# A change to a kernel

A Trainium2 kernel in raw Bass. Each change is traced through the code before it is run; then its result is given, and at the end why.

## The inputs

From the reference program:

~~~python
D_MODEL = 1024
BATCH = 1
SEQ = 512
DEPTH = 1
GRID_W = 64
CTX_LEN = 256
MIX_WIDTH = D_MODEL
HG_WIDTH = MIX_WIDTH // 2
HG_HEADS = 4
HG_KDIM = 128
HG_KEYS = HG_HEADS * HG_KDIM
HG_VDIM = HG_WIDTH // HG_HEADS
SC_WIDTH = MIX_WIDTH - HG_WIDTH
CONV_W = 3
CHUNK = 32
N_EXPERTS = 16
EC_CAPACITY = 2
EXPERT_DFF = 2 * D_MODEL
N_MOD = 6
EPS = 1e-6
IN_COLS = 3 * HG_KEYS + 2 * HG_WIDTH + 3 * SC_WIDTH
PLE_DIM = 256
NSA_HEADS = 8
NSA_GROUPS = 2
NSA_HPG = NSA_HEADS // NSA_GROUPS
HEAD_DIM = 64
CMP_LEN = 32
CMP_STRIDE = 16
CMP_HIDDEN = 256
SEL_LEN = 64
SEL_TOP = 16
WINDOW = 512
Q_BLOCK = 128
FORCE_SCORE = 1e4
CONV_CH = 512
CONV_WIDTH = 31
D_FF = 2816
FFN_CONV_WIDTH = 3
NEG = -1e30
NSA_Q = NSA_HEADS * HEAD_DIM
NSA_KV = 3 * 2 * NSA_GROUPS * HEAD_DIM
NSA_GATE = 3 * NSA_HEADS
CONV_IN = 2 * CONV_CH
MERGE = 2 * D_MODEL
N_IN = NSA_Q + NSA_KV + NSA_GATE + CONV_IN + MERGE
_drawn_inputs = setup_inputs
def setup_inputs(seed=0):
    out = dict(first_inputs(seed))
    for name, value in second_inputs(seed + 1).items():
        if name != "x":
            out[name + "_2"] = value
    return out
def setup_inputs(seed=0):
    import zlib
    import numpy as np
    out = dict(_drawn_inputs(seed))
    spreads = {}
    factors = {'ctx': 7.592,
     'c_ctx': 8.0,
     'norm_mix': 4.583,
     'norm_ffn': 7.118,
     'hg_norm': 8.0,
     'g_mix_2': 2.791,
     'cmp_pos_k_2': 24.063,
     'cmp_pos_v_2': 22.939,
     'conv_b_2': 4.027,
     'conv_ln_g_2': 2.899,
     'conv_ln_b_2': 8.0,
     'b_conv_out_2': 4.956,
     'ffn_conv_b_2': 4.112,
     'g_ple_2': 27.463}
    for name, (base, spread) in spreads.items():
        noise = np.random.default_rng([zlib.crc32(name.encode()), seed]).standard_normal(out[name].shape)
        drawn = base * np.exp(spread * noise) if base else spread * noise
        out[name] = jnp.asarray(drawn.astype(out[name].dtype))
    for name, factor in factors.items():
        out[name] = (out[name] * factor).astype(out[name].dtype)
    return out
~~~

## The kernel

This version passes the check below. Parts that the changes do not touch are left out, as marked.

~~~python
from contextlib import ExitStack
import concourse.bass as bass
from concourse import mybir
F32 = mybir.dt.float32
F32R = mybir.dt.float32r
I32 = mybir.dt.int32
ALU = mybir.AluOpType
ACT = mybir.ActivationFunctionType
AX = mybir.AxisListType
P = 128
T = 512
D = 1024
# ... lines 13 to 17 left out
SEMS = (
# ... lines 19 to 23 left out
    "a_mix", "v_mix", "xt", "sq", "sqs", "wsq", "a_route", "v_route", "pe_back", "xt_back", "v_gather", "a_up", "v_up", "hT", "ys",
# ... lines 25 to 33 left out
def build_program(nc, I, out):
    ctx = ExitStack()
    with ctx:
        s = {n: ctx.enter_context(nc.semaphore("s_" + n)) for n in DMA_SEMS + SEMS}
        at, bank_of, count = {}, {}, {}
        def up(ins, name, *key):
            ins.then_inc(s[name], 1)
            count[name] = at[(name, *key)] = at[name] = count.get(name, 0) + 1
        def so_far(name):
            return count.get(name, 0)
        def val(name, *key):
            return at.get((name, *key) if key else name, 1) if counting else at[(name, *key) if key else name]
# ... lines 46 to 53 left out
        ctx.enter_context(nc.sbuf_tensor("gap", [P, 16], F32))
        low, high = lay("low", 0, M, F32), lay("high", M, NW - M, F32)
        banks = [ctx.enter_context(nc.psum_tensor(f"bank{i}", [P, 512], F32)) for i in range(8)]
# ... lines 57 to 130 left out
        osb, osq = gE, v3(mem(2048, M + 2048), 4)
# ... lines 132 to 175 left out
        last, ssq, red = small[:, 118:122], small[:, 122:138], small[:, 138:142]
# ... lines 177 to 303 left out
        ZF, VI, ZB, QC, GC, GATEC, VC_, GATEB, WO = range(9)
# ... lines 305 to 347 left out
        def v_divide(v, c, pieces=range(4)):
            for i in pieces:
                z = quarter(c, i)
                v.wait_ge(s["hi"], val("hi", c, i))
                up(v.tensor_tensor(low_part(c)[:, z], whole(c)[:, z], high_part(c)[:, z].bitcast(F32), ALU.subtract),
                   "lo_v", c, i)
# ... lines 354 to 369 left out
        def sync(sp):
# ... lines 371 to 430 left out
            for n in (0, 1, 2, 15, *range(3, 15), *range(16, NBLK)):
# ... lines 432 to 440 left out
                if n == 15:
                    sp.wait_ge(s["v_mix"], val("v_mix", "on", 3))
# ... lines 443 to 504 left out
        def freed(c):
            fixed = {ZF: ("pe_proj", "cgate", 0, 1), VI: ("pe_proj", "vctx", 1), ZB: ("pe_proj", "sigb", 3),
                     QC: ("pe_proj", "q", 3), GC: ("pe_proj", "gtok", 3), GATEC: ("pe_fill", "c", 3),
# ... lines 508 to 520 left out
        def tensor(pe):
            turn = {"order": list(range(8)), "i": 0}
            free, ready = {}, set()
            def after(b):
                if b in free:
                    pe.wait_ge(s[free[b][0]], val(*free[b]))
            def take(key, *reader):
# ... lines 528 to 530 left out
                free[b], bank_of[key] = reader, b
                return banks[b]
            def claim(b, key, *reader):
                after(b)
                free[b], bank_of[key] = reader, b
                return banks[b]
# ... lines 537 to 668 left out
                    o = take(("cf", t, half), "a_proj", "cf", t, half)
                    up(turn_blocks(o, [ctok[:, t, 512 * half + 128 * j:512 * half + 128 * j + 128] for j in range(4)]),
                       "pe_proj", "cf", t, half)
            pe.wait_ge(s["rows"], 16 * len(rows1))
            o = take(("pt2",), "v_pre", "pt2")
            up(turn_blocks(o, [stage[:, i, :] for i in range(1, 5)]), "pe_pre", "pt2")
            turn["order"], turn["i"] = [4, 5, 6, 7], 0
            for t in range(4):
                o = take(("vtok", t), "a_proj", "vtok", t)
                up(project_tokens(o, VI, t, UH, UL), "pe_proj", "vtok", t)
                if t == 1:
                    ctx_gate(ZF, 0)
            for t in range(2):
                o = take(("vctx", t), "a_proj", "vctx", t)
                up(project_tokens(o, VI, t, HCH, HCL), "pe_proj", "vctx", t)
            ctx_state(0)
            ctx_gate(ZB, 1)
            for h in range(4):
                o = take(("sigb", h), "a_proj", "sigb", h)
                up(project(o[:, :], ZB, h, UH, UL), "pe_proj", "sigb", h)
            ctx_state(1)
            for h in range(4):
                o = take(("q", h), "a_proj", "q", h)
                up(project(o[:, :], QC, h, UH, UL), "pe_proj", "q", h)
            for t in range(4):
                o = take(("gtok", t), "a_proj", "gtok", t)
                up(project_tokens(o, GC, t, UH, UL), "pe_proj", "gtok", t)
            def ada_rows():
                pe.wait_ge(s["consts"], val("consts", "ones256"))
                pe.wait_ge(s["acc"], val("acc", 31))
                for b in range(2):
                    o = claim(b, ("adaR", b), "adaR", b)
                    part = acc[:, 2048 * b:2048 * b + 2048].rearrange("p (j g m) -> p g j m", j=4, g=4)
                    for g in range(4):
                        ins = pe.matmul(v3(o[32 * g:32 * g + 32, :], 4), ones256[:, 0:32], part[:, g], start=True, stop=True)
                    up(ins, "pe_ada", "rows", b)
            def ada_rest():
                o = claim(3, ("adaR",), "adaT", "rest")
                for b in range(2):
                    pe.wait_ge(s["adaR"], val("adaR", b))
                    for j in range(4):
                        n = 32 * b + 8 * j
                        ins = pe.matmul(o[:, n:n + 8].rearrange("p (g r) -> p g r", r=2), adarows[b][:, 128 * j:128 * j + 128],
                                        ident[:, 0:P:32].unsqueeze(2).to_broadcast([P, 4, 2]), start=True, stop=True)
                up(ins, "pe_ada", "rest")
            def conv(which, j):
                c, reader = VC_, ("v_fill", "u", j)
                o = take(("cv", which, j), *reader)
                up(project(o[:, :], c, j, UH, UL), "pe_fill", which, j)
            def conv_half(which, j, half):
                c, reader = (GATEB, ("v_fill", "yb", j)) if which == "b" else (GATEC, ("a_fill", "c", j))
                if half == 0:
                    claim(6, ("cv", which, j), *reader)
                ins = project(banks[6][:, :], c, j, UH, UL, ks=range(4 * half, 4 * half + 4))
                if half:
                    up(ins, "pe_fill", which, j)
            def gla(d):
                K = gK[d]
                pe.wait_ge(s["v_gla"], val("v_gla", "gates", d))
                for t in range(4):
                    o = take(("kt", d, t), "a_gla" if t % 2 else "v_gla", "kt", d, t)
                    up(turn_blocks(o, [K[:, h, 128 * t:128 * t + 128] for h in range(4)]), "pe_gla", "kt", d, t)
                if d == 0:
                    ada_rest()
                def scored(t):
                    o = take(("sc", d, t), "v_gla", "sc", d, t)
                    z = slice(128 * t, 128 * t + 128)
                    for h in range(4):
                        ins = pe.matmul(o[:, 128 * h:128 * h + 128], gE[:, h, z], gD[:, h, z], start=True, stop=True)
                    up(ins, "pe_scores", d, t)
                scored(0)
                for t in range(4):
                    if t < 3:
# ... lines 742 to 748 stand in the diff
                                        vtok[:, t, 128 * h:128 * h + 128], start=d == 0 and h == 0, stop=False,
                                        skip_group_check=True)
                    up(ins, "pe_gla", "o", d, t)
                def scan_products(i):
                    os_ = [(n_, take(("kv", d, n_), "state", d, n_)) for n_ in (i, i + 1) if n_ < 15]
                    if i == 0:
                        pe.wait_ge(s["v_gla"], val("v_gla", "kt", d, 2))
                        pe.wait_ge(s["a_gla"], val("a_gla", "kt", d, 3))
                    for h in range(4):
                        for n_, o in os_:
                            t, c = divmod(15 - n_ if d else n_, 4)
                            pp = slice(32 * c, 32 * c + 32)
                            ins = pe.matmul(o[:, 128 * h:128 * h + 128], gB[pp, t, 128 * h:128 * h + 128],
                                            vtok[pp, t, 128 * h:128 * h + 128], start=True, stop=True)
                    up(ins, "pe_scan", d, i)
                def from_states(q):
                    pe.wait_ge(s["state"], val("state", d, 4 * q + 2))
                    if q == 0:
                        pe.wait_ge(s["v_proj"], val("v_proj", "s0", d))
                    for h in range(4):
                        for i in range(4 * q, 4 * q + 4):
                            n = 15 - i if d else i
                            t, c = divmod(n, 4)
                            prev = Sring[:, (i - 1) % 7, h, :] if i else S0[:, d, h, :]
                            ins = pe.matmul(banks[t][32 * c:32 * c + 32, 128 * h:128 * h + 128],
                                            gD[:, h, 32 * n:32 * n + 32], prev, start=False, stop=False,
                                            skip_group_check=True)
                    up(ins, "pe_inter", d, q)
                turn["order"], turn["i"] = [4, 5, 7], 0
                for i in range(8):
                    scan_products(2 * i)
                    conv_half("b" if d else "c", i // 2, i % 2)
                    if i in (2, 4, 6, 7):
                        from_states((i - 1) // 2)
                turn["order"], turn["i"] = [4, 5, 6, 7], 0
            ada_rows()
            gla(0)
            for j in range(4):
                conv("v", j)
            gla(1)
            mixh = [MH[:, k, :] for k in range(4)] + YH
            mixl = [ML[:, k, :] for k in range(4)] + [YL[:, k, :] for k in range(4)]
            def wout(c, os_, js, ks, first, last_, *ready_key):
                wh, wl = tiles(c, 8)
                for k in ks:
                    weights(c, k, 8)
                    if k >= 4:
                        pe.wait_ge(s["g_y"], val("g_y", k - 4))
                    else:
                        pe.wait_ge(s["v_mix"], val("v_mix", "ml", 3))
                    for o, j in zip(os_, js):
                        z = slice(128 * j, 128 * j + 128)
                        ins = three(o[:, :], wh[:, k, z], wl[:, k, z], mixh[k], mixl[k], k == first, k == last_)
                return ins
            def square_sum(g, *reader):
                o = take(("st", g), *reader)
                pe.wait_ge(s["sqs"], val("sqs", g, 7))
                up(pe.matmul(o[:, :], onesD, SUMMED[g], start=True, stop=True), "pe_sq", g, 7, 0)
            res = [take(("res", j), "xt", "res", j) for j in range(4)]
            wout(WO, res, range(4), range(4, 8), 4, 3)
            turn["order"] = [0, 1, 2, 3]
            for t in range(4):
                o = take(("mix", t), "v_mix", "ml", t)
                pe.wait_ge(s["v_mix"], val("v_mix", "on", t))
                up(turn_blocks(o, [osb[:, t, 128 * h:128 * h + 128] for h in range(4)]), "pe_mix", "o", t)
            for t in range(4):
                pe.wait_ge(s[f"x{t // 2}"], 32)
                for half in range(2):
                    o = take(("xr", t, half), "a_mix", "xr", t, half)
                    up(turn_blocks(o, [xres[:, t, 512 * half + 128 * j:512 * half + 128 * j + 128] for j in range(4)]),
                       "pe_mix", "xr", t, half)
            for j in range(4):
                up(wout(WO, [res[j]], [j], range(4), 4, 3), "pe_mix", "res", j)
# ... lines 822 to 856 left out
            def keep_busy(n):
                for _ in range(n):
                    pe.matmul(banks[spare][:, 0:256], ident, ones256, start=True, stop=True)
            def token_rows(t, half, js=range(4)):
                if js[0] == 0:
                    take(("h2", t, half), "a_route", "h2", t, half)
                o = banks[bank_of["h2", t, half]]
# ... lines 864 to 927 left out
            def expert_up(p, kind, k, *between):
# ... lines 929 to 933 left out
                for r in range(2):
                    pe.wait_ge(s["v_gather"], val("v_gather", "xs", p, 2 * k + r))
                    for fc in range(4):
                        o = banks[4 * kind + fc]
# ... lines 938 to 1184 left out
            def compressed_values(i):
# ... lines 1186 to 1188 left out
                for g in range(2):
                    ins = pe.matmul(banks[i % 2][64 * g:64 * g + 64, :], VC[32 * i:32 * i + 32, g, :],
# ... lines 1191 to 1193 left out
            def values(un):
                i, br = un // 2, un % 2
                Tb, ob = PTr[un % 2], (un // 2) % 2
                if br == 0:
                    after(ob)
                    free[ob] = ("ol", i)
                elif i:
                    compressed_values(i)
                for kt in range(4):
                    n = min(kt, 2)
                    reader = "turned_v" if n == 1 else "turned_a"
                    for g in range(2):
                        pe.wait_ge(s[reader], val(reader, un, g, n))
                        ins = pe.matmul(banks[ob][64 * g:64 * g + 64, 128 * kt:512], VS[:, br, kt, 64 * g:64 * g + 64],
# ... lines 1208 to 1324 left out
        def scalar(a):
            def bank(*key):
                return banks[bank_of[key]] if key in bank_of else banks[0]
# ... lines 1328 to 1336 left out
            def square(g, d, ready_key, which=0, gain=1.0):
# ... lines 1338 to 1343 left out
                up(a.activation(bufs[k % 2], XT[:, d, :], ACT.Square, scale=gain), "sq", g, d, which)
# ... lines 1345 to 1352 left out
            for i in range(4):
                if i % 2 == 0:
                    a.wait_ge(s[f"x{i // 2}"], 16)
                up(a.activation(xn[:, i, :], xtok[:, i, :], ACT.Square, accum_out=ss[:, i:i + 1]), "a_pre", "sqx", i)
# ... lines 1357 to 1381 left out
            for i in range(2):
                if i:
                    a.wait_ge(s["a_pre"], val("a_pre", "sqc", 0))
                up(a.activation(xn[:, 3, :], ctok[:, i, :], ACT.Square, accum_out=ss[:, 4 + i:5 + i]), "a_pre", "sqc", i)
# ... lines 1386 to 1420 left out
                if d:
                    a.wait_ge(s["pe_scores"], val("pe_scores", 0, 3))
                    a.wait_ge(s["state"], val("state", 0, 14))
                a.activation(dec, gB.rearrange("p h (n c) -> p h n c", c=32)[:, :, :, 0 if d else 31], ACT.Exp)
                up(a.activation(gE, gB, ACT.Exp, scale=-1.0), "a_gla", "e", d)
                if d:
                    a.wait_ge(s["pe_inter"], val("pe_inter", 0, 3))
                up(a.activation(gD, gB, ACT.Exp), "a_gla", "d", d)
            def tokens(d):
                for t in (1, 3):
                    a.wait_ge(s["pe_gla"], val("pe_gla", "kt", d, t))
                    up(copy(gB[:, t, :], bank("kt", d, t)[:, :]), "a_gla", "kt", d, t)
            a.wait_ge(s["pe_proj"], val("pe_proj", "zf"))
            for h in range(4):
                up(a.activation(gA[:, h, :], bank("sig", h)[:, :], ACT.Sigmoid), "a_proj", "sig", h)
            for t in range(2):
                for half in range(2):
                    a.wait_ge(s["pe_proj"], val("pe_proj", "cf", t, half))
                    up(copy(CF[:, 4 * half:4 * half + 4, 128 * t:128 * t + 128], v3(bank("cf", t, half)[:, :], 4)),
                       "a_proj", "cf", t, half)
            a.wait_ge(s["v_proj"], val("v_proj", "hcm"))
            up(copy(HCH, CF), "a_proj", "hch")
            for t in range(4):
                a.wait_ge(s["pe_proj"], val("pe_proj", "vtok", t))
                up(copy(vtok[:, t, :], bank("vtok", t)[:, :]), "a_proj", "vtok", t)
                if t == 1:
                    ctx_gate(0)
            a_divide(a, ZB)
            for t in range(2):
                a.wait_ge(s["pe_proj"], val("pe_proj", "vctx", t))
                up(copy(vctx[:, t, :], bank("vctx", t)[:, :]), "a_proj", "vctx", t)
            ctx_gate(1)
            for h in range(4):
                a.wait_ge(s["pe_proj"], val("pe_proj", "sigb", h))
                a.wait_ge(s["acc"], val("acc", 21))
                up(a.activation(U[:, h, :], bank("sigb", h)[:, :], ACT.Sigmoid), "a_proj", "sigb", h)
                if h == 0:
                    a_divide(a, QC)
            for h in range(4):
                a.wait_ge(s["pe_proj"], val("pe_proj", "q", h))
                up(copy(qT[:, h, :], bank("q", h)[:, :]), "a_proj", "q", h)
                if h == 1:
                    a_divide(a, GC)
            gates(0)
            for t in range(4):
                a.wait_ge(s["pe_proj"], val("pe_proj", "gtok", t))
                up(a.activation(gtok[:, t, :], bank("gtok", t)[:, :], ACT.Silu), "a_proj", "gtok", t)
                if t == 1:
                    a_divide(a, GATEC)
            for b in range(2):
                a.wait_ge(s["pe_ada"], val("pe_ada", "rows", b))
                up(copy(adarows[b], bank("adaR", b)[:, :]), "adaR", b)
            tokens(0)
            for j in range(4):
                a.wait_ge(s["pe_fill"], val("pe_fill", "c", j))
                up(copy(u[:, j, :], bank("cv", "c", j)[:, :]), "a_fill", "c", j)
                if j < 2:
                    a_divide(a, VC_, [2 * j, 2 * j + 1])
            gates(1)
            a_divide(a, GATEB)
            for j in range(2):
                a.wait_ge(s["v_fill"], val("v_fill", "u", j))
                up(a.activation(ymix[:, j, :], u[:, j, :], ACT.Copy, scale=col["conv_w"][:, 4 + j:5 + j]), "a_fill", "y0", j)
            tokens(1)
            for j in range(2, 4):
                a.wait_ge(s["v_fill"], val("v_fill", "u", j))
                up(a.activation(ymix[:, j, :], u[:, j, :], ACT.Copy, scale=col["conv_w"][:, 4 + j:5 + j]), "a_fill", "y0", j)
            for j in range(4):
                a.wait_ge(s["v_fill"], val("v_fill", "yb", j))
                if j < 3:
                    a.wait_ge(s["v_fill"], val("v_fill", "y2", j + 1))
                up(copy(YH[j], ymix[:, j, :]), "a_fill", "yh", j)
                if j < 2:
# ... lines 1494 to 1505 stand in the diff
                z = slice(128 * t, 128 * t + 128)
                a.wait_ge(s["pe_mix"], val("pe_mix", "o", t))
                up(copy(MH[:, :, z], v3(bank("mix", t)[:, :], 4)), "a_mix", "mh", t)
            for t in range(4):
                for half in range(2):
                    a.wait_ge(s["pe_mix"], val("pe_mix", "xr", t, half))
                    up(copy(XT[:, 4 * half:4 * half + 4, 128 * t:128 * t + 128], v3(bank("xr", t, half)[:, :], 4)),
                       "a_mix", "xr", t, half)
            a_divide(a, WO + 1)
            for d in range(8):
                square(1, d, ("res", d))
            a.activation(small[:, 592:593], epst, ACT.Sqrt)
            a.wait_ge(s["pe_route"], val("pe_route", "aff"))
            up(a.activation(roott, v3(bank("aff")[:, 0:256], 4)[:, :, 32], ACT.Sqrt, bias=epst), "a_route", "root")
            a.activation(small[:, 593:594], epst, ACT.Exp)
            a.wait_ge(s["v_route"], val("v_route", "affs"))
            up(a.activation(flat(aff), flat(aff), ACT.Exp), "a_route", "affe")
            for t in range(4):
                for half in range(2):
                    a.wait_ge(s["pe_route"], val("pe_route", "h2", t, half))
                    up(a.activation(H2[:, t, 512 * half:512 * half + 512], bank("h2", t, half)[:, :], ACT.Copy,
                                    scale=rtok[:, t:t + 1]), "a_route", "h2", t, half)
            def ple_kept(n):
                t, h = divmod(n, 2)
                a.wait_ge(s["pe_ple"], val("pe_ple", "e", n))
                up(copy(E[:, t, 512 * h:512 * h + 512], bank("e", n)[:, :]), "a_ple", "e", n)
            for p in range(8):
                a.wait_ge(s["pe_up"], val("pe_up", p, 0, 3))
                if p:
                    a.wait_ge(s["v_up"], val("v_up", p - 1, 3))
                for fc in range(4):
                    up(a.activation(stm[:, fc, :], bank("up", p, 0, fc)[:, :], ACT.Silu), "a_up", p, fc)
                if p == 3:
                    for n in range(4):
                        ple_kept(n)
                if p:
                    a.wait_ge(s["pe_down"], val("pe_down", p - 1, 3))
                if p == 1:
                    for j in range(8):
                        a.wait_ge(s["pe_back"], val("pe_back", j))
                        up(copy(XT[:, j, :], bank("back", j)[:, :]), "xt_back", j)
                for fc in range(4):
                    a.wait_ge(s["pe_up"], val("pe_up", "h", p, fc))
                    up(copy(flat(hT[:, 4 * fc:4 * fc + 4, :]), bank("hT", p, fc)[:, :]), "hT", p, fc)
                if p == 2:
                    for j in range(2):
                        a.wait_ge(s["pe_ple"], val("pe_ple", "pt", j))
                        up(copy(ptokT[:, j, :], bank("pt", j)[:, :]), "a_ple", "pt", j)
                if p == 3:
                    for n in range(4, 7):
                        ple_kept(n)
                a.wait_ge(s["pe_down"], val("pe_down", p, 3))
                if p:
                    a.wait_ge(s["pe_comb"], val("pe_comb", p - 1, 7))
                if p == 7:
                    up(copy(ys[:, 0:128], bank("y", p, 0)[:, 0:128]), "ys", p, "first")
                    up(copy(ys[:, 128:512], bank("y", p, 0)[:, 128:512]), "ys", p, 0)
                    continue
                for f in range(2):
                    up(copy(ys[:, 512 * f:512 * f + 512], bank("y", p, f)[:, :]), "ys", p, f)
                if p == 3:
                    ple_kept(7)
            a_divide(a, CG, [0])
            for d in range(8):
                a.wait_ge(s["xt"], val("xt", "moe", 7, d))
                a.wait_ge(s["v_fin1"], val("v_fin1", "gain"))
                up(a.activation(U2H[:, d, :], XT[:, d, :], ACT.Copy, scale=gain12[:, d:d + 1]), "u2h", 1, d)
                square(2, d, ("moe", 7, d))
                if d < 3:
                    a_divide(a, CG, [d + 1])
            a.activation(small[:, 592:593], epst, ACT.Ln)
            a_divide(a, CV)
            a.wait_ge(s["pe_sq"], val("pe_sq", 2, 7, 0))
# ... lines 1579 to 1625 left out
            def high_output(i):
# ... lines 1627 to 1629 left out
                up(copy(OH[:, i, :], banks[i % 2][:, :]), "oh", i)
# ... lines 1631 to 1681 left out
            for d in range(8):
# ... lines 1683 to 1686 left out
                if d == 3:
                    for j in range(4):
                        a.wait_ge(s["v_mrg"], val("v_mrg", "xc", j))
                        up(a.activation(csq[:, j, :], CO[:, j, :], ACT.Square), "a_mrg", "csq", j)
# ... lines 1691 to 1771 left out
            def squares(t, h):
# ... lines 1773 to 1775 left out
                up(a.activation(spent[t % 2], Y[:, t, 512 * h:512 * h + 512], ACT.Square, accum_out=ssf[:, t, h:h + 1]),
# ... lines 1777 to 1798 left out
        def vector(v):
            def bank(*key):
                return banks[bank_of[key]] if key in bank_of else banks[0]
# ... lines 1802 to 1829 left out
            for t in range(4):
                if t == 3:
                    ada_bias(ada_order[0])
                    v_divide(v, ZF, [0])
# ... lines 1834 to 1856 left out
            v_divide(v, ZF, [1])
# ... lines 1858 to 1860 left out
            v_divide(v, ZF, [2])
# ... lines 1862 to 1869 left out
            v_divide(v, ZF, [3])
# ... lines 1871 to 1888 left out
            up(v.tensor_tensor(lb, lb0, lbm, ALU.mult), "v_pre", "lb0")
            own_wait("v_pre")
            up(v.tensor_scalar(oml, lb, -1.0, 1.0, ALU.mult, ALU.add), "v_pre", "lb1")
            own_wait("v_pre")
            up(v.tensor_scalar(noml, oml, -1.0, None, ALU.mult), "v_pre", "lb")
            def ctx_gate(d):
                v.wait_ge(s["a_proj"], val("a_proj", "cln", d, 3))
                for h in range(4):
                    _, o_, n_ = gate_scalars(d, h)
                    x_ = cB[:, h, ::-1] if d else cB[:, h, :]
                    v.tensor_tensor_scan(x_, ones256, x_, 0.0, ALU.mult, ALU.add)
                    up(v.tensor_scalar(cA[:, h, :], cA[:, h, :], n_, o_, ALU.mult, ALU.add), "v_proj", "ck1", d, h)
                own_wait("v_proj")
                up(v.tensor_copy(last, cB[:, :, 0 if d else 255]), "v_proj", "last", d)
                v.wait_ge(s["a_proj"], val("a_proj", "cexp", d, 3))
                up(v.tensor_tensor(cA, cA, cB, ALU.mult), "v_proj", "kc", d)
            def ctx_state(d):
                for t in range(2):
                    v.wait_ge(s["pe_proj"], val("pe_proj", "ck", d, t))
                    up(v.tensor_copy(cK[:, t, :], bank("ck", d, t)[:, :]), "v_proj", "ck", d, t)
                v.wait_ge(s["pe_proj"], val("pe_proj", "s0", d))
                up(v.tensor_copy(S0[:, d, :, :].rearrange("p h v -> p (h v)"), bank("s0", d)[:, :]), "v_proj", "s0", d)
            def ada_sums(n0, n1):
                for n in range(n0, n1):
                    k, q = divmod(n, 4)
                    i, filled = ada_slot(n)
                    o = acc[:, 1024 * q:1024 * q + 1024]
                    v.wait_ge(s[f"g{i}"], 16 * filled + 16)
                    if k == 0:
                        v.wait_ge(s["a_pre"], val("a_pre", "cp"))
                        ins = v.tensor_scalar(o, ada_in[i], CP[:, k, 0:1], None, ALU.mult)
                    else:
                        v.wait_ge(s["acc"], val("acc", n - 4))
                        ins = v.scalar_tensor_tensor(out=o, in0=ada_in[i], scalar=CP[:, k, 0:1], in1=o, op0=ALU.mult, op1=ALU.add)
                    up(ins, "acc", n)
            def gates(d):
                K = gK[d]
                v.wait_ge(s["a_gla"], val("a_gla", "ln", d, 3))
                for h in range(4):
                    _, o_, n_ = gate_scalars(d, h)
                    x_ = gB[:, h, ::-1] if d else gB[:, h, :]
                    v.tensor_tensor_scan(x_, resets, x_, 0.0, ALU.mult, ALU.add)
                    ins = v.tensor_scalar(K[:, h, :], K[:, h, :], n_, o_, ALU.mult, ALU.add)
                up(ins, "v_gla", "k", d)
                if d:
                    gated(0)
                v.wait_ge(s["a_gla"], val("a_gla", "e", d))
                up(v.tensor_tensor(gE, gE, K, ALU.mult), "v_gla", "ek", d)
                v.wait_ge(s["a_gla"], val("a_gla", "d", d))
                v.wait_ge(s["a_proj"], val("a_proj", "q", 3))
                v.tensor_tensor(gD, gD, qT, ALU.mult)
                db = dec.rearrange("p h n -> p (h n)").unsqueeze(2).to_broadcast([P, 64, 32])
                v.wait_ge(s["v_gla"], val("v_gla", "ek", d))
                up(v.tensor_tensor(K.rearrange("p h (n c) -> p (h n) c", c=32), gE.rearrange("p h (n c) -> p (h n) c", c=32),
                                   db, ALU.mult), "v_gla", "gates", d)
            v_divide(v, VI)
            v.wait_ge(s["pe_pre"], val("pe_pre", "pt2"))
            up(v.tensor_copy(flat(PT[:, 1:5, :]), bank("pt2")[:, :]), "v_pre", "pt2")
            v.wait_ge(s["consts"], val("consts", "all"))
            v.wait_ge(s["a_proj"], val("a_proj", "cf", 1, 1))
            for d in range(8):
                ins = v.tensor_scalar(CF[:, d, :], CF[:, d, :], mod[:, 1, d:d + 1], adaT[:, d, 1:2], ALU.mult, ALU.add)
            up(ins, "v_proj", "hcm")
            v.wait_ge(s["a_proj"], val("a_proj", "hch"))
            up(v.tensor_tensor(HCL, CF, HCH.bitcast(F32), ALU.subtract), "v_proj", "hc")
            ada_sums(0, 12)
            ctx_gate(0)
            v_divide(v, ZB)
            ctx_state(0)
            ada_sums(12, 22)
            ctx_gate(1)
            v_divide(v, QC)
            ctx_state(1)
# ... lines 1962 to 1974 stand in the diff
                v.wait_ge(s["a_fill"], val("a_fill", "c", j))
                up(v.tensor_tensor(u[:, j, :], bank("cv", "v", j)[:, :], u[:, j, :], ALU.mult), "v_fill", "u", j)
            def convolved(j):
                y, x_ = (z.rearrange("p (r c) -> p r c", c=64) for z in (ymix[:, j, :], u[:, j, :]))
                v.wait_ge(s["v_fill"], val("v_fill", "u", j))
                v.wait_ge(s["a_fill"], val("a_fill", "y0", j))
                up(v.scalar_tensor_tensor(out=y[:, :, 1:64], in0=x_[:, :, 0:63], scalar=cw[:, j:j + 1], in1=y[:, :, 1:64],
                                          op0=ALU.mult, op1=ALU.add), "v_fill", "y1", j)
                v.wait_ge(s["v_fill"], val("v_fill", "y1", j))
                up(v.scalar_tensor_tensor(out=y[:, :, 0:63], in0=x_[:, :, 1:64], scalar=cw[:, 8 + j:9 + j], in1=y[:, :, 0:63],
                                          op0=ALU.mult, op1=ALU.add), "v_fill", "y2", j)
            def gla(d):
                for t in (0, 2):
                    v.wait_ge(s["pe_gla"], val("pe_gla", "kt", d, t))
                    up(v.tensor_copy(gB[:, t, :], bank("kt", d, t)[:, :]), "v_gla", "kt", d, t)
                if d == 0:
                    v.wait_ge(s["pe_ada"], val("pe_ada", "rest"))
                    up(v.tensor_tensor(adaT[:, 16:48, :], bank("adaR")[:, 0:64].rearrange("p (t r) -> p t r", r=2),
                                       col["b_ada"][:, 16:48].unsqueeze(2).to_broadcast([P, 32, 2]), ALU.add), "adaT", "rest")
                if d:
                    v.wait_ge(s["pe_gla"], val("pe_gla", "o", 0, 3))
                for i in range(2):
                    up(v.memset(scT[i], 0.0), "v_gla", "sc0", d, i)
                mk = blkmask[d].bitcast(I32).unsqueeze(1).to_broadcast([P, 4, 128])
                own_wait("v_gla")
                for t in range(4):
                    v.wait_ge(s["pe_scores"], val("pe_scores", d, t))
                    if t > 1:
                        v.wait_ge(s["pe_gla"], val("pe_gla", "o", d, t - 2))
# ... lines 2004 to 2010 stand in the diff
                        prev = Sring[:, (i - 1) % 7, :, :] if i else S0[:, d, :, :]
                        if i:
                            v.wait_ge(s["state"], val("state", d, i - 1))
                        if i > 6:
                            v.wait_ge(s["pe_inter"], val("pe_inter", d, (i - 6) // 4))
                        elif d:
                            v.wait_ge(s["pe_inter"], val("pe_inter", 0, 3))
                        v.wait_ge(s["pe_scan"], val("pe_scan", d, i - i % 2))
                        for h in range(4):
                            ins = v.scalar_tensor_tensor(out=Sring[:, i % 7, h, :], in0=prev[:, h, :], scalar=dec[:, h, n:n + 1],
                                                         in1=bank("kv", d, i)[:, 128 * h:128 * h + 128], op0=ALU.mult,
                                                         op1=ALU.add)
# ... lines 2023 to 2035 stand in the diff
            gates(1)
            for j in range(1, 4):
                gated(j)
# ... lines 2039 to 2045 stand in the diff
            v.wait_ge(s["a_mix"], val("a_mix", "ssq"))
            up(v.reciprocal(ssq, ssq), "v_mix", "rs")
            own_wait("v_mix")
            for t in range(4):
                o4 = v3(osb[:, t, :], 4)
                up(v.tensor_tensor(o4, o4, ssq[:, 4 * t:4 * t + 4].unsqueeze(2).to_broadcast([P, 4, 128]), ALU.mult),
                   "v_mix", "os", t)
                own_wait("v_mix")
                up(v.tensor_tensor(osb[:, t, :], osb[:, t, :], gtok[:, t, :], ALU.mult), "v_mix", "on", t)
            for t in range(4):
                z = slice(128 * t, 128 * t + 128)
                v.wait_ge(s["a_mix"], val("a_mix", "mh", t))
                up(v.tensor_tensor(ML[:, :, z], v3(bank("mix", t)[:, :], 4), MH[:, :, z].bitcast(F32), ALU.subtract),
                   "v_mix", "ml", t)
            v_divide(v, WO + 1)
            v.wait_ge(s["a_mix"], val("a_mix", "xr", 3, 1))
            v.wait_ge(s["adaT"], val("adaT", "rest"))
            v.memset(flat(WRm), 0.0)
            up(v.tensor_copy(msrc[:, 8:16], adaT[:, 24:32, 0]), "v_route", "shift")
            up(v.scalar_tensor_tensor(out=msrc[:, 0:8], in0=adaT[:, 32:40, 0], scalar=1.0, in1=col["norm_ffn"],
                                      op0=ALU.add, op1=ALU.mult), "v_route", "msrc")
            v.wait_ge(s["v_route"], val("v_route", "msrc"))
            up(v.tensor_tensor(WRm[:, :, 0:16], WR, msrc[:, 0:8].unsqueeze(2).to_broadcast([P, 8, 16]), ALU.mult),
               "v_route", "wrm")
            for d in range(8):
                if d == 4:
                    v.wait_ge(s["pe_route"], val("pe_route", "brow"))
                    up(v.tensor_copy(brow, bank("brow")[:, 0:16]), "v_route", "brow")
                    v.wait_ge(s["pe_route"], val("pe_route", "mt"))
                    up(v.tensor_copy(mT, bank("mt")[0:16, 0:128]), "v_route", "mT")
                if d == 5:
                    v.wait_ge(s["pe_route"], val("pe_route", "mp"))
                    for h in range(2):
                        z = slice(64 * h, 64 * h + 64)
                        ins = v.tensor_copy(mperm[z, :].rearrange("p (v k r) -> p v k r", v=2, k=4),
                                            bank("mp")[z, 0:32].rearrange("p (r v k h) -> p v k r h", r=2, v=2, k=4)[:, :, :, :, h])
                    up(ins, "v_route", "mp")
                v.wait_ge(s["pe_mix"], val("pe_mix", "res", d))
                up(v.scalar_tensor_tensor(out=XT[:, d, :], in0=bank("res", d)[:, :], scalar=adaT[:, 16 + d, 0:1],
                                          in1=XT[:, d, :], op0=ALU.mult, op1=ALU.add), "xt", "res", d)
            v.wait_ge(s["pe_sq"], val("pe_sq", 1, 7, 0))
            up(v.tensor_copy(sums, bank("st", 1)[0:64, :]), "v_route", "lg")
            v.wait_ge(s["pe_route"], val("pe_route", "aff"))
            turned = v3(bank("aff")[:, 0:256], 4)
            v.wait_ge(s["a_route"], val("a_route", "root"))
            up(v.reciprocal(rtok, roott), "v_route", "rtok")
            own_wait("v_route")
            up(v.tensor_tensor(aff, turned[:, :, 0:16], rtok.unsqueeze(2).to_broadcast([P, 4, 16]), ALU.mult),
               "v_route", "affl")
            own_wait("v_route")
            up(v.tensor_tensor(aff, aff, brow.unsqueeze(1).to_broadcast([P, 4, 16]), ALU.add), "v_route", "affb")
            rb = red.unsqueeze(2).to_broadcast([P, 4, 16])
            own_wait("v_route")
            up(v.tensor_reduce(red, aff, AX.X, ALU.max), "v_route", "mx")
            own_wait("v_route")
            up(v.tensor_tensor(aff, aff, rb, ALU.subtract), "v_route", "affs")
            v.wait_ge(s["a_route"], val("a_route", "affe"))
            up(v.tensor_reduce(red, aff, AX.X, ALU.add), "v_route", "sm")
            own_wait("v_route")
            up(v.reciprocal(red, red), "v_route", "rs")
            own_wait("v_route")
            up(v.tensor_tensor(aff, aff, rb, ALU.mult), "v_route", "affn")
            v.wait_ge(s["pe_route"], val("pe_route", "affT"))
            up(v.tensor_copy(wk[0], bank("affT")[0:16, :]), "v_route", "affT")
            for r in range(8):
                o8 = top[:, 8 * r:8 * r + 8]
                own_wait("v_route")
                up(v.max(o8, wk[r % 2]), "v_route", "max", r)
                own_wait("v_route")
                up(v.match_replace(out=wk[1 - r % 2], in_to_replace=o8, in_values=wk[r % 2], imm_value=-1.0), "v_route", "rep", r)
            own_wait("v_route")
            up(v.tensor_scalar(wk[0], wk[0], 0.0, None, ALU.is_lt), "v_route", "hit")
            own_wait("v_route")
            up(v.tensor_tensor_scan(wk[1], ones256[0:16, 0:1].to_broadcast([16, T]), wk[0], 0.0, ALU.mult, ALU.add), "v_route", "place")
            v.wait_ge(s["pe_route"], val("pe_route", "hit"))
# ... lines 2121 to 2187 left out
                    up(v.tensor_tensor(o, bank("up", p, 1, fc).rearrange("a (p k) -> a p k", k=4),
                                       stm[:, fc, :].rearrange("a (p k) -> a p k", k=4), ALU.mult), "v_up", p, fc)
# ... lines 2190 to 2223 left out
            for d in range(1, 8):
# ... lines 2225 to 2228 left out
                if d in (1, 3, 5):
                    v_divide(v, CG, [d // 2 + 1])
# ... lines 2231 to 2244 left out
            v_divide(v, CV)
# ... lines 2246 to 2269 left out
            for j in range(4):
# ... lines 2271 to 2278 left out
                if j == 1:
                    v_divide(v, KV)
# ... lines 2281 to 2295 left out
            v_divide(v, KVG)
# ... lines 2297 to 2307 left out
            v_divide(v, Q2)
# ... lines 2309 to 2364 left out
            def low_output(i):
                v.wait_ge(s["oh"], val("oh", i))
                up(v.tensor_tensor(OL[:, i, :], banks[i % 2][:, :], OH[:, i, :].bitcast(F32), ALU.subtract), "ol", i)
# ... lines 2368 to 2377 left out
            for un in range(8):
# ... lines 2379 to 2385 left out
                if un > 3:
                    v_divide(v, WO2, [un - 4])
# ... lines 2388 to 2426 left out
            v_divide(v, GA1)
            conv_taps(13)
            for d in range(8):
                v.wait_ge(s["a_mrg"], val("a_mrg", "ga", d))
                up(v.tensor_tensor(YAo[:, d, :], YAo[:, d, :], ytmp[d % 2], ALU.mult), "v_mrg", "ga", d)
                if d in (1, 5):
                    v_divide(v, GA1 + 1 if d == 1 else GB1)
# ... lines 2434 to 2439 left out
            v_divide(v, GB1 + 1)
# ... lines 2441 to 2455 left out
            v_divide(v, CO2)
# ... lines 2457 to 2461 left out
            for d in range(8):
# ... lines 2463 to 2469 left out
                if d in (1, 2, 3, 4):
                    v_divide(v, WO3, [d - 1])
            merged_rest(7)
            v_divide(v, WO3 + 1)
# ... lines 2474 to 2477 left out
            for d in range(8):
# ... lines 2479 to 2485 left out
                if d == 4:
                    v_divide(v, UP, [0, 1])
                    gained(3, 4, col["g_ffn"])
                    v_divide(v, UP, [2, 3])
# ... lines 2490 to 2493 left out
            v_divide(v, UP + 1)
# ... lines 2495 to 2512 left out
            for t in range(22):
# ... lines 2514 to 2526 left out
                if t > 1 and t % 2 == 0:
                    v_divide(v, UP + t // 2 + 1)
            for n in range(44):
# ... lines 2530 to 2536 left out
                for i, (k0, nk) in enumerate(KD):
                    if kk - k0 == nk // 2:
                        v_divide(v, DN + 3 * h + i + 1)
# ... lines 2540 to 2547 left out
            v_divide(v, PG + 1)
# ... lines 2549 to 2682 left out
~~~

## The check

Each version is built for the chip and then run in the instruction-level simulator with its race detector on. The run must end, and the outputs must be finite and agree with the reference within bounds. A version can fail by a data race, a semaphore race, a deadlock, NaN or inf, wrong values, a read of memory that it has not written, or a refusal by the build. The simulator fills memory that was never written with NaN and refuses most reads of bytes that still belong to an earlier tile.

## Change 1, to the kernel above

~~~diff
--- before.py
+++ after.py
@@ -742,7 +742,7 @@
                         scored(t + 1)
                     if d == 0:
                         after(t)
-                        free[t] = ("v_mix" if t % 2 else "a_mix", "osb", t)
+                        free[t] = ("a_mix", "osb", t) if t % 2 else ("v_mix", "ssq", t)
                     pe.wait_ge(s["v_gla"], val("v_gla", "sc", d, t))
                     for h in range(4):
                         ins = pe.matmul(banks[t][:, 128 * h:128 * h + 128], scT[t % 2][:, 128 * h:128 * h + 128],
@@ -1494,12 +1494,9 @@
                     a_divide(a, WO, [2 * j, 2 * j + 1])
             a.wait_ge(s["pe_inter"], val("pe_inter", 1, 3))
             for t in range(4):
-                if t % 2 == 0:
+                up(a.activation(osq[:, t, :], banks[t][:, :], ACT.Square), "a_mix", "osq", t)
+                if t % 2:
                     up(copy(osb[:, t, :], banks[t][:, :]), "a_mix", "osb", t)
-                    a.wait_ge(s["a_mix"], val("a_mix", "osb", t))
-                else:
-                    a.wait_ge(s["v_mix"], val("v_mix", "osb", t))
-                up(a.activation(osq[:, t, :], osb[:, t, :], ACT.Square), "a_mix", "osq", t)
             a.wait_ge(s["v_mix"], val("v_mix", "ssq", 3))
             up(a.activation(ssq, ssq, ACT.Sqrt, bias=epst, scale=1.0 / 128), "a_mix", "ssq")
             for t in range(4):
@@ -1962,13 +1959,12 @@
             ada_sums(22, 32)
             v_divide(v, GC)
             gates(0)
+            v_divide(v, GATEC)
             grow = gainrow.unsqueeze(1).to_broadcast([P, 4, 128])
             v.wait_ge(s["small"], 64)
-            for t in range(4):
+            def gate_gain(t):
                 v.wait_ge(s["a_proj"], val("a_proj", "gtok", t))
                 up(v.tensor_tensor(v3(gtok[:, t, :], 4), v3(gtok[:, t, :], 4), grow, ALU.mult), "v_proj", "gtok", t)
-                if t == 1:
-                    v_divide(v, GATEC)
             cw = col["conv_w"]
             def gated(j):
                 v.wait_ge(s["pe_fill"], val("pe_fill", "v", j))
@@ -2004,7 +2000,6 @@
                     up(v.copy_predicated(v3(scT[t % 2], 4), mk, v3(bank("sc", d, t)[:, :], 4)), "v_gla", "sc", d, t)
                 if d:
                     v_divide(v, GATEB)
-                    convolved(0)
                 for i in range(16):
                     n = 15 - i if d else i
                     if i < 15:
@@ -2023,13 +2018,15 @@
                         up(ins, "state", d, i)
                     if d == 0 and i in (4, 6, 8, 10):
                         v_divide(v, VC_, [i // 2 - 2])
+                    if d == 0 and i in (5, 7, 9, 11):
+                        gate_gain((i - 5) // 2)
                     if d and i in (3, 7, 11, 15):
                         j = i // 4
                         v.wait_ge(s["pe_fill"], val("pe_fill", "b", j))
                         v.wait_ge(s["v_fill"], val("v_fill", "y2", j))
                         up(v.tensor_tensor(ymix[:, j, :], bank("cv", "b", j)[:, :], ymix[:, j, :], ALU.mult), "v_fill", "yb", j)
-                    if d and i in (1, 3, 6):
-                        convolved({1: 1, 3: 2, 6: 3}[i])
+                    if d and i in (1, 3, 6, 9):
+                        convolved({1: 0, 3: 1, 6: 2, 9: 3}[i])
                     if d and i in (5, 7, 9, 11):
                         v_divide(v, WO, [(i - 5) // 2])
             gla(0)
@@ -2039,7 +2036,7 @@
             gla(1)
             v.wait_ge(s["pe_inter"], val("pe_inter", 1, 3))
             for t in range(4):
-                if t % 2:
+                if t % 2 == 0:
                     up(v.tensor_copy(osb[:, t, :], banks[t][:, :]), "v_mix", "osb", t)
                 v.wait_ge(s["a_mix"], val("a_mix", "osq", t))
                 up(v.tensor_reduce(ssq[:, 4 * t:4 * t + 4], v3(osq[:, t, :], 4), AX.X, ALU.add), "v_mix", "ssq", t)
~~~

### Trace

1. The diff, hunk by hunk.
- Hunk 1 (TensorE): the reader recorded in `free[t]` for banks 0 to 3 becomes `("a_mix","osb",t)` for odd t and `("v_mix","ssq",t)` for even t.
- Hunk 2 (ScalarE): `osq[:, t, :]` is squared straight from `banks[t]` for every t. The `osb` copy moves to odd t. The two waits on "osb" are removed.
- Hunk 3 (VectorE): `v_divide(v, GATEC)` moves ahead of the `small` wait. The `gtok` gain loop becomes `gate_gain(t)`.
- Hunk 4: `convolved(0)` is removed from before the scan loop.
- Hunk 5: `gate_gain(0..3)` runs at d = 0, i = 5, 7, 9, 11. `convolved(0..3)` runs at d = 1, i = 1, 3, 6, 9.
- Hunk 6: the VectorE copy `banks[t]` to `osb` moves to even t.

2. Hunks 2 and 6 together: who reads banks 0 to 3. Both engines start from the same wait, `wait_ge(s["pe_inter"], val("pe_inter", 1, 3))`, and neither waits on the other before its loop.
- ScalarE: t = 0 squares bank 0. t = 1 squares bank 1 and copies bank 1. t = 2 squares bank 2. t = 3 squares and copies bank 3. The loop now holds no wait.
- VectorE: t = 0 runs `tensor_copy(osb[:, 0, :], banks[0][:, :])`, then waits for "osq" 0 and reduces. t = 1 waits for "osq" 1 and reduces. t = 2 copies bank 2, then waits for "osq" 2. t = 3 waits for "osq" 3 and reduces.

3. Does anything separate the two reads of bank 0? The ScalarE Square of `banks[0][:, :]` is the first instruction after its `pe_inter` wait. The VectorE copy of `banks[0][:, :]` is the first instruction after its own. The wait `v.wait_ge(s["a_mix"], val("a_mix", "osq", t))` stands after the copy, so it orders the reduce only. The removed `a.wait_ge(s["v_mix"], val("v_mix", "osb", t))` has no counterpart. Both accesses cover all 128 partitions and all 512 columns, so every quadrant of bank 0 is shared. The Trainium skill, "PSUM — Partial Sum Buffer", states that two different engines on one bank and quadrant at once raise a collision error, a ScalarE read against a VectorE read included, and that colliding readers mostly get wrong data. In the passing code each bank had one reader: ScalarE for even t, VectorE for odd t, with the Square taken from `osb` in SBUF. Bank 0 now has two unordered readers released by the same increment.

4. The same question for the other banks. The VectorE copy of bank 2 follows only the wait for "osq" 1. The ScalarE Square of bank 2 follows "osq" 1 and "osb" 1 on its queue with no wait. The two can overlap, which is a second conflict of the same kind. Banks 1 and 3 are read by ScalarE alone.

5. Hunk 1: is the bank released only after its last reader? After `turn["order"] = [0, 1, 2, 3]`, `take(("mix", t), ...)` reuses these banks. The middle lines of `take` are left out. Its form matches `claim`, which calls `after(b)`.
- Even t: the "ssq" t increment comes from the reduce, which follows the wait for "osq" t and is queued behind the VectorE copy of the bank. It covers both readers.
- Odd t: "osb" t is the second ScalarE read, queued behind the Square.
- The keys ("a_mix","osb",1), ("a_mix","osb",3), ("v_mix","ssq",0) and ("v_mix","ssq",2) are all produced, so `val` finds them.
The release is sound, and it does nothing for the read against read in step 3.

6. The writes to `osb` before its in-place scaling "os".
- Odd t is written by ScalarE. The last such copy, "osb" 3, is queued ahead of the Sqrt "a_mix" "ssq", and VectorE waits on `val("a_mix", "ssq")` before the reciprocal. That counter value includes both copies.
- Even t is written by VectorE. `own_wait("v_mix")` after "rs" stands between those copies and "os".
- `osb` is `gE`, last read by the d = 1 scores. Both writers wait on "pe_inter" (1, 3), which TensorE issues after those matmuls.
- `osq` is now written directly after the `pe_inter` wait, with no "osb" wait ahead of it. What else occupies `mem(2048, M + 2048)` is in lines left out.
`osb` is ordered on both engines.

7. Hunks 4 and 5, `convolved` against "yb". At i = 1, `convolved(0)` runs. At i = 3, j = 0 waits for "y2" 0, already issued at i = 1, and `convolved(1)` follows. At i = 6, `convolved(2)` runs. At i = 7, j = 1 needs "y2" 1 from i = 3. At i = 9, `convolved(3)` runs. At i = 11, j = 2 needs "y2" 2 from i = 6. At i = 15, j = 3 needs "y2" 3 from i = 9. No wait on `v_fill` points forward on its own queue.

8. Is there a cycle through ScalarE? `convolved(j)` needs "y0" j, which needs "u" j and, for j = 2 and 3, `tokens(1)`. All of these come before the d = 1 scan. The "yh" j copy waits for "yb" j and "y2" j + 1. "yh" 0 is met at i = 3, and `a_divide(a, WO, [0, 1])` follows it. VectorE's `v_divide(v, WO, [0])` at i = 5 is therefore served. "yh" 1 needs "yb" 1 (i = 7) and "y2" 2 (i = 6), after which pieces 2 and 3 are divided. VectorE asks for them at i = 9 and 11. At i = 9 `convolved(3)` comes first and needs nothing new. The chain runs forward throughout.

9. Hunk 3 and `gate_gain`.
- `v_divide(v, GATEC)` waits on "hi" from `a_divide(a, GATEC)`, issued after the Silu "gtok" 1. That Silu depends on GC being divided, which VectorE does earlier. The old position waited on the same events.
- `gate_gain(t)` keeps its wait on "a_proj" "gtok" t and follows the `small` wait.
- The product is read at "on", many own waits later.
- The "gtok" increments of `v_proj` now come later. The printed waits on `v_proj`, such as "s0" d, use counts recorded before them, and only VectorE increments that semaphore.
- A wait on ("v_proj","gtok") is not among the printed lines.
These moves close without a fault.

10. Legality. An activation reading fp32 PSUM and writing SBUF is allowed on ScalarE, and the VectorE copy has one PSUM input. No space is added.

11. Weighing. The schedule moves in hunks 3 to 5 close, the bank release closes, and no deadlock or unwritten read appears. One fault remains. ScalarE's Square and VectorE's copy read bank 0 with nothing ordering them on any schedule, and bank 2 repeats this two trips later. With the race detector on, the run should stop at bank 0 with a PSUM bank conflict. A pass would need the detector to ignore two reads of one bank.

Verdict before the run: it fails with a data race (chance of passing: 8 in 100).

### Result

The version failed with a data race.

~~~text
PsumBankConflict: PSUM bank conflict (core 0): Activation READ(bank0) and the earlier DVE READ(bank0) both use PSUM bank 0, partitions 0-31, and nothing orders them: the earlier instruction is DVE instruction #333 and engine Activation is only synchronized with DVE instructions through #332.
Prior Instruction I-2885 : DVE TensorCopy wait:S[s_pe_inter]>=8 out=[dt.float32@f_30976_2048_set:[[2048, 128], [1, 512]]] in=[dt.float32@bank0_set:[[512, 128], [1, 512]]]  update:S[s_v_mix]++1
Current Instruction I-974 : ACT Activation wait:S[s_pe_inter]>=8 out=[dt.float32@high_set+2048:[[28288, 128], [1, 512]]] in=[dt.float32@bank0_set:[[512, 128], [1, 512]], 0, 1, 0] func=ActivationFunctionType.Square  update:S[s_a_mix]++1
~~~

## Trying a fix

Step 3 found this fault: DVE TensorCopy #333 and ScalarE's Square both read bank0 on `s_pe_inter` >= 8 alone. Step 4's bank 2 has the same slip. The copy must follow "osq" t, so VectorE's existing wait moves above it, mending both banks.

~~~diff
--- before.py
+++ after.py
@@ -2037,7 +2037,7 @@
             v.wait_ge(s["pe_inter"], val("pe_inter", 1, 3))
             for t in range(4):
+                v.wait_ge(s["a_mix"], val("a_mix", "osq", t))
                 if t % 2 == 0:
                     up(v.tensor_copy(osb[:, t, :], banks[t][:, :]), "v_mix", "osb", t)
-                v.wait_ge(s["a_mix"], val("a_mix", "osq", t))
                 up(v.tensor_reduce(ssq[:, 4 * t:4 * t + 4], v3(osq[:, t, :], 4), AX.X, ALU.add), "v_mix", "ssq", t)
             v.wait_ge(s["a_mix"], val("a_mix", "ssq"))
~~~

Each VectorE copy of banks 0 and 2 now follows the completed Square, and ScalarE's loop waits on nothing from VectorE, so no cycle arises. Counts are unchanged, and "ssq" t still covers both readers for TensorE. The message shows Activation synchronized through DVE #332, directly before the old copy, so the early `osq` writes look ordered too. A fault in left-out lines, such as a wait on the moved "gtok" counts, remains the risk. Chance of passing: 90 in 100.

The patched version passed the check.

The run confirms that waiting for "osq" t before the copy leaves the two reads of bank 0, and the two of bank 2, ordered; the patched version was not run on a chip. The patch cures the fault and keeps every hunk of the change. It makes each copy wait for the Square of the same bank, and an overlap of those two is what the bank rule forbids. The moved `gate_gain` and `convolved` calls passed along with it, and no run tested them alone.

## Why change 1 failed

The rule comes from the Trainium skill, "PSUM — Partial Sum Buffer": two engines may not use one bank and quadrant at once, reads against reads included. Before the change each bank had one reader in this loop, because the Square read `osb` in SBUF.

A chip could be harmed: by that page, overlapping reads raise the collision error and mostly return wrong data, and nothing in the failing version keeps the two reads from overlapping (not run).

The trace in hindsight. Step 3 decided it, and it holds. Step 4's conflict on bank 2 was not reached in the failing run, since that run stopped at bank 0; the patched version orders that pair too. The result settles step 11's doubt: the detector does count two reads of one bank. Step 5 rested on the left-out middle of `take`, step 6 on the left-out layout behind `osq`, and step 9 on unprinted waits on `v_proj`. The patched version keeps hunk 1 and the moves of steps 7 to 9, which supports them in the simulator only.

To carry over. When a change points an activation at a PSUM bank in place of its SBUF copy, or moves the evacuating copy to another engine, list the readers of each bank by engine. Two engines that use one bank and quadrant, whether they read or write, need waits that put one access after the other, directly or through another engine; a shared wait on the producer does not order them.
